# A change to a kernel

A Trainium2 kernel in Tile. Each change is traced through the code before it is run; then its result is given, and at the end why.

## The inputs

From the reference program:

~~~python
D_MODEL = 2048
BATCH = 1
SEQ = 256
DEPTH = 1
GRID_W = 64
CTX_LEN = 256
EPS = 1e-6
ATT_HEADS = 16
ATT_KV_HEADS = 4
ATT_GROUP = ATT_HEADS // ATT_KV_HEADS
ATT_HEAD_DIM = 128
ATT_WIDTH = ATT_HEADS * ATT_HEAD_DIM
ATT_KV_WIDTH = ATT_KV_HEADS * ATT_HEAD_DIM
WINDOW = 128
Q_BLOCK = 128
ROPE_BASE = 10000.0
HG_HEADS = 16
HG_EXPAND = 128
HG_HEAD_V = 128
HG_FDIM = HG_HEADS * HG_EXPAND
HG_VDIM = HG_HEADS * HG_HEAD_V
CHUNK = 64
LB_REST_INIT = 1.5
N_BRANCH = 2
OFF_ATT_Q = 0
OFF_ATT_K = OFF_ATT_Q + ATT_WIDTH
OFF_ATT_V = OFF_ATT_K + ATT_KV_WIDTH
OFF_ATT_G = OFF_ATT_V + ATT_KV_WIDTH
OFF_HG_Q = OFF_ATT_G + ATT_WIDTH
OFF_HG_FF = OFF_HG_Q + HG_FDIM
OFF_HG_FB = OFF_HG_FF + HG_FDIM
OFF_HG_I = OFF_HG_FB + HG_FDIM
OFF_HG_G = OFF_HG_I + HG_VDIM
OFF_MERGE = OFF_HG_G + HG_VDIM
IN_COLS = OFF_MERGE + N_BRANCH * D_MODEL
kernel_name = 'hybrid_hgrn2_swa_sink_block'
_drawn_inputs = setup_inputs
def setup_inputs(seed: int = 0) -> dict:
    key = jax.random.key(seed)
    ks = jax.random.split(key, 17)
    f32 = jnp.float32
    nrm = lambda k, shape: jax.random.normal(k, shape, dtype=f32)
    return {
        'x': nrm(ks[0], (BATCH, SEQ, D_MODEL)),
        'c': nrm(ks[1], (BATCH, D_MODEL)),
        'ctx': nrm(ks[2], (BATCH, CTX_LEN, D_MODEL)),
        'c_ctx': nrm(ks[3], (D_MODEL,)),
        'w_ada': nrm(ks[4], (DEPTH, D_MODEL, 3 * D_MODEL)) * (0.5 * D_MODEL ** -0.5),
        'b_ada': nrm(ks[5], (DEPTH, 3 * D_MODEL)) * 0.02,
        'norm_gain': 1.0 + 0.02 * nrm(ks[6], (DEPTH, D_MODEL)),
        'w_in': nrm(ks[7], (DEPTH, D_MODEL, IN_COLS)) * D_MODEL ** -0.5,
        'b_merge': nrm(ks[8], (DEPTH, N_BRANCH, D_MODEL)) * 0.02,
        'lb_logits_fwd': (0.1 * nrm(ks[9], (DEPTH + 1, HG_FDIM))).at[-1].add(LB_REST_INIT),
        'lb_logits_bwd': (0.1 * nrm(ks[10], (DEPTH + 1, HG_FDIM))).at[-1].add(LB_REST_INIT),
        'hgrn_norm_gain': 1.0 + 0.02 * nrm(ks[11], (DEPTH, HG_VDIM)),
        'w_o_hgrn': nrm(ks[12], (DEPTH, HG_VDIM, D_MODEL)) * HG_VDIM ** -0.5,
        'sink_logits': nrm(ks[13], (DEPTH, ATT_HEADS)) * 0.5,
        'w_o_attn': nrm(ks[14], (DEPTH, ATT_WIDTH, D_MODEL)) * ATT_WIDTH ** -0.5,
        'w_out': nrm(ks[15], (DEPTH, D_MODEL, D_MODEL)) * D_MODEL ** -0.5,
        'final_norm_gain': 1.0 + 0.02 * nrm(ks[16], (D_MODEL,)),
    }
def setup_inputs(seed=0):
    import zlib
    import numpy as np
    out = dict(_drawn_inputs(seed))
    spreads = {}
    factors = {'ctx': 6.502,
     'c_ctx': 3.121,
     'b_ada': 5.965,
     'norm_gain': 8.0,
     'b_merge': 21.596,
     'lb_logits_fwd': 2.936,
     'lb_logits_bwd': 2.984,
     'hgrn_norm_gain': 39.943,
     'sink_logits': 8.0,
     'final_norm_gain': 8.418}
    for name, (base, spread) in spreads.items():
        noise = np.random.default_rng([zlib.crc32(name.encode()), seed]).standard_normal(out[name].shape)
        drawn = base * np.exp(spread * noise) if base else spread * noise
        out[name] = jnp.asarray(drawn.astype(out[name].dtype))
    for name, factor in factors.items():
        out[name] = (out[name] * factor).astype(out[name].dtype)
    return out
~~~

## The kernel

This version passes the check below. Parts that the changes do not touch are left out, as marked.

~~~python
from contextlib import ExitStack
import concourse.bass as bass
import concourse.tile as tile
from concourse import mybir
from concourse._compat import with_exitstack
F32 = mybir.dt.float32
F32R = mybir.dt.float32r
U8 = mybir.dt.uint8
AF = mybir.ActivationFunctionType
ALU = mybir.AluOpType
PSUM = bass.MemoryType.PSUM
P = 128
D = 2048
T = 256
KT = D // P
HD = 128
EPS = 1e-6
NEG = -3.0e38
PRIO = 100000
C_Q, C_K, C_V, C_G = 0, 2048, 2560, 3072
C_HQ, C_FF, C_FB, C_HI, C_HG = 5120, 7168, 9216, 11264, 13312
C_MA, C_MB = 15360, 17408
K_ID = 0
K_COS = 128
K_SIN = K_COS + 2 * HD
K_TRI = K_SIN + 2 * HD
K_END = K_TRI + 2 * P
LEVELS = (1, 2, 4, 8, 16, 32, 64)
@with_exitstack
def block_kernel(ctx: ExitStack, tc: tile.TileContext, x, c, cx, c_ctx, w_ada, b_ada, norm_gain, w_in,
# ... lines 31 to 33 left out
    def pl(name, bufs=1, **kw):
        return tc.tile_pool(name=name, bufs=bufs, **kw)
    base = ctx.enter_context(pl("base"))
    wp = ctx.enter_context(pl("wp"))
    pj = ctx.enter_context(pl("pj", 4, space=PSUM))
    ps = ctx.enter_context(pl("ps", 1, space=PSUM))
    def row_bcast(src, n):
        return bass.AP(src.tensor, src.offset, [[0, P], [1, n]])
    def wload(w, row0, nk, col0, ncol, rp=None):
        raw = (rp or wp).tile([P, 1024], F32, tag="raw", name="raw", bufs=4)
        rv = raw[:, : len(col0) * nk * ncol].rearrange("p (g k c) -> p g k c", g=len(col0), k=nk)
        for g, co in enumerate(col0):
            nc.sync.dma_start(rv[:, g], w[row0: row0 + nk * P, co: co + ncol].rearrange("(k p) c -> p k c", p=P))
        return raw, rv
    def wchunk(w, row0, nk, col0, ncol):
        cl = col0 if isinstance(col0, tuple) else (col0,)
        raw, rv = wload(w, row0, nk, cl, ncol)
        h = wp.tile([P, 1024], F32R, tag="wh", name="wh", bufs=3)
        lo = wp.tile([P, 1024], F32R, tag="wl", name="wl", bufs=3)
        n = len(cl) * nk * ncol
        with tc.high_priority(PRIO):
            act.activation(h[:, :n], raw[:, :n], AF.Copy)
            dve.tensor_tensor(lo[:, :n], raw[:, :n], h[:, :n].bitcast(F32), op=ALU.subtract)
        parts = [(h[:, g * nk * ncol: (g + 1) * nk * ncol].rearrange("p (k c) -> p k c", k=nk),
                  lo[:, g * nk * ncol: (g + 1) * nk * ncol].rearrange("p (k c) -> p k c", k=nk)) for g in range(len(cl))]
        return parts if isinstance(col0, tuple) else parts[0]
    def mm3(o, s, m, first, last):
        pe.matmul(o, s[0], m[0], start=first, stop=False)
        pe.matmul(o, s[0], m[1], start=False, stop=False)
        pe.matmul(o, s[1], m[0], start=False, stop=last)
    def bank(name="pj"):
        return pj.tile([P, 512], F32, tag="pj", name=name)
    def proj_tok(w, col0, src, toks, also=None):
        banks = [bank() for _ in toks]
        for k0 in range(0, KT, 2):
            h, lo = wchunk(w, k0 * P, 2, col0, 512)
            for i, t in enumerate(toks):
                for j in range(2):
                    mm3(banks[i], src(k0 + j, t), (h[:, j, :], lo[:, j, :]), k0 + j == 0, k0 + j == KT - 1)
            if also:
                also(k0)
        return banks
    def proj_col_chunk(banks, ch, k0, ntok, nk=4, j0=0):
        h, lo = ch
        for i in range(2):
            cs = slice(i * P, (i + 1) * P)
            for j in range(j0, j0 + nk):
                kt = k0 + j
                mm3(banks[i][:, :ntok], (h[:, j, cs], lo[:, j, cs]), (xH[:, kt, :ntok], xL[:, kt, :ntok]),
                    kt == 0, kt == KT - 1)
    def proj_col(w, col0, ntok):
        banks = [bank() for _ in range(2)]
        for k0 in range(0, KT, 4):
            proj_col_chunk(banks, wchunk(w, k0 * P, 4, col0, 256), k0, ntok)
        return banks
    cs = base.tile([P, K_END], F32, name="cs")
    ident = cs[:, K_ID: K_ID + P]
    mk = base.tile([P, 8, P], U8, name="mk")
    mhalf = base.tile([P, 8], F32, name="mhalf")
    pool.memset(mhalf, -0.5)
    ones = base.tile([P, P], F32, name="ones")
    pool.memset(ones, 1.0)
    zeros = base.tile([P, T], F32, name="zeros")
    pool.memset(zeros, 0.0)
    xH = base.tile([P, KT, 512], F32R, tag="xH", name="xH")
    xL = base.tile([P, KT, 512], F32R, tag="xL", name="xL")
    bH = base.tile([P, KT, T], F32R, name="bH")
    bL = base.tile([P, KT, T], F32R, name="bL")
    cols = base.tile([P, P], F32, name="cols")
    lbc = base.tile([P, 4, 16], F32, name="lbc")
    turn = [0]
    def alt():
        turn[0] ^= 1
        return f"al{turn[0] + 1}"
    def rstd_of(ss, n, rs):
        w = ss.shape[1]
        pool.tensor_scalar(rs, ss, 1.0 / n, EPS, op0=ALU.mult, op1=ALU.add)
        pool.tensor_tensor(rs, rs, mhalf[:, :w], op=ALU.pow)
    def x_st(kt, t):
        sl = slice(t * P, (t + 1) * P)
        return xH[:, kt, sl], xL[:, kt, sl]
    def ada_unit(u, rp, cT):
        pa = ps.tile([P, 512], F32, tag="al1", name="pa")
        for k0 in range(0, KT, 4):
# ... lines 118 to 121 left out
        part = rp.tile([P, 256], F32, tag="part", name="part", bufs=2)
        act.activation(part, pa[:, :256], AF.Copy)
        tq = ps.tile([P, 512], F32, tag="tp", name="tq")
        for q in range(2):
            pe.transpose(tq[:, q * P: (q + 1) * P], part[:, q * P: (q + 1) * P], ident)
        red = rp.tile([P, 2, 2], F32, tag="red", name="red", bufs=2)
        dve.tensor_reduce(red, tq[:, :256].rearrange("p (q g r) -> p q r g", q=2, g=4)[:, :, 0:2, :],
                          mybir.AxisListType.X, ALU.add)
        return red
    def gate_chunk(acc, g, k0):
        wr = wload(w_ada, k0 * P, 2, (4096 + 512 * g,), 512)[1][:, 0]
        for j in range(2):
            cc = cg[:, k0 + j: k0 + j + 1]
            if k0 + j == 0:
                dve.tensor_scalar(acc, wr[:, j, :], cc, None, op0=ALU.mult)
            else:
                dve.scalar_tensor_tensor(acc, wr[:, j, :], cc, acc, op0=ALU.mult, op1=ALU.add)
    def gate_end(acc, g):
        tq = ps.tile([P, 512], F32, tag="tp", name="tqg")
        for q in range(4):
            pe.transpose(tq[:, q * P: (q + 1) * P], acc[:, q * P: (q + 1) * P], ident)
        red = base.tile([P, 4], F32, tag="redg", name="redg")
        dve.tensor_reduce(red, tq.rearrange("p (q k) -> p q k", q=4), mybir.AxisListType.X, ALU.add)
        gv = gcol[:, 4 * g: 4 * g + 4]
        dve.tensor_tensor(gv, red, gv, op=ALU.add)
    cg = base.tile([P, KT], F32, name="cg")
    gcol = base.tile([P, KT], F32, name="gcol")
    with pl("st", reuse_waits="tile") as st:
        cT = st.tile([P, KT, 32], F32, name="cT")
        rows = st.tile([P, P], F32, name="rows")
        crow = st.tile([48, P], F32, name="crow")
        rv = lambda a: a.rearrange("(r p) -> r p", p=P)
        with tc.high_priority(3 * PRIO):
# ... lines 155 to 158 left out
            csig = st.tile([32, P], F32, name="csig")
            act.activation(csig, crow[:32], AF.Sigmoid)
            dve.tensor_tensor(crow[:32], csig, crow[:32], op=ALU.mult)
            tp = ps.tile([P, 512], F32, tag="tp", name="tp")
# ... lines 163 to 167 left out
        xr = [st.tile([P, D], F32, tag=f"xr{i}", name=f"xr{i}") for i in range(4)]
# ... lines 169 to 174 left out
        tp = ps.tile([P, 512], F32, tag="tp", name="tp")
        pe.transpose(tp[:, :P], rows, ident)
        dve.tensor_copy(cols, tp[:, :P])
        ssx = st.tile([P, 4], F32, name="ssx")
        ssy = st.tile([P, 4, 4], F32, name="ssy")
        rsx = st.tile([P, 4], F32, name="rsx")
        def load_x():
            for i in range(4):
                with tc.high_priority(2 * PRIO):
                    nc.sync.dma_start(xr[i], (x if i < 2 else cx)[(i % 2) * P: (i % 2 + 1) * P, :])
        def scale_x():
            for i in range(4):
                for n in range(4):
                    sq = base.tile([P, 512], F32, tag="sm", name="sq", bufs=2)
                    act.activation(sq, xr[i][:, n * 512: (n + 1) * 512], AF.Square, accum_out=ssy[:, i, n: n + 1])
                dve.tensor_reduce(ssx[:, i: i + 1], ssy[:, i, :], mybir.AxisListType.X, ALU.add)
                rstd_of(ssx[:, i: i + 1], D, rsx[:, i: i + 1])
                dve.tensor_scalar(xr[i], xr[i], rsx[:, i: i + 1], None, op0=ALU.mult)
        mod = st.tile([P, 2, KT, 2], F32, name="mod")
        def modulation(u, s):
            with tc.high_priority(2 * PRIO):
                modulation_(u, s)
        def modulation_(u, s):
            red = ada_unit(8 * s + u, st, cT)
            bcol = cols[:, 16 * s + 2 * u: 16 * s + 2 * u + 2].unsqueeze(2).to_broadcast([P, 2, 2])
            mv = mod[:, s, 2 * u: 2 * u + 2, :]
            dve.tensor_tensor(mv, red, bcol, op=ALU.add)
            if s == 1:
                dve.tensor_scalar(mv, mv, 1.0, None, op0=ALU.add)
                ngc = cols[:, 32 + 2 * u: 34 + 2 * u].unsqueeze(2).to_broadcast([P, 2, 2])
                dve.tensor_tensor(mv, mv, ngc, op=ALU.mult)
        def bounds():
            l4 = cols[:, 48:112].rearrange("p (d r h) -> p d r h", d=2, r=2)
            lm = st.tile([P, 2, 16], F32, name="lm")
            le = st.tile([P, 2, 2, 16], F32, name="le")
# ... lines 210 to 217 left out
            mkf = wp.tile([P, 1024], F32, tag="raw", name="mkf", bufs=4)
# ... lines 219 to 224 left out
        first = [(bank(), bank()), (bank(), bank()),
                 tuple(ps.tile([P, 512], F32, tag=tg, name="pf") for tg in ("o", "al2"))]
        for u in range(8):
# ... lines 228 to 235 left out
            for kt in range(2 * u, 2 * u + 2):
                tk = ps.tile([P, 512], F32, tag="tp", name="tk")
                for i in range(4):
                    pe.transpose(tk[:, i * P: (i + 1) * P], xr[i][:, kt * P: (kt + 1) * P], ident)
                xm = base.tile([P, 512], F32, tag="sm", name="xm", bufs=2)
                for i in range(2):
                    ts_ = slice(i * T, (i + 1) * T)
                    dve.tensor_scalar(xm[:, ts_], tk[:, ts_], mod[:, 1, kt, i: i + 1], mod[:, 0, kt, i: i + 1],
                                      op0=ALU.mult, op1=ALU.add)
                act.activation(xH[:, kt, :], xm, AF.Copy)
                dve.tensor_tensor(xL[:, kt, :], xm, xH[:, kt, :].bitcast(F32), op=ALU.subtract)
            proj_col_chunk(first[0], ch[0], 2 * u, 512, 2)
            proj_col_chunk(first[1], ch[1], 2 * u, 512, 2)
            proj_col_chunk(first[2], ch2, 4 * (u // 2), 512, 2, 2 * (u % 2))
    with pl("hg", reuse_waits="tile") as hp:
        def forget(banks, d, h0, F):
            for i in range(2):
                sg = base.tile([P, 512], F32, tag="sm", name="sg", bufs=2)
                act.activation(sg, banks[i], AF.Sigmoid)
                dve.tensor_scalar(F[:, i, :], sg, lbc[:, 2 + d, h0 + i: h0 + i + 1],
                                  lbc[:, d, h0 + i: h0 + i + 1], op0=ALU.mult, op1=ALU.add)
        def pair(g, p, v, vc, gate, F, banks_q):
            h0 = 4 * g + 2 * p
            hs = slice(2 * p * HD, (2 * p + 2) * HD)
            A = hp.tile([P, 4, 512], F32, tag="A", name="A")
            E = hp.tile([P, 2, 2, T], F32, tag="AT", name="E")
            qT = hp.tile([P, 512], F32, tag="qT", name="qT")
            ksum = hp.tile([P, 512], F32, tag="ksum", name="ksum")
            def v3(ap):
                return ap.rearrange("p (h t) -> p h t", h=2)
            for d in range(2):
                act.activation(v3(A[:, 3 * d, :]), F[d][:, :, 0:T], AF.Identity, scale=-1.0, bias=1.0)
# ... lines 268 to 277 left out
            wT = hp.tile([P, 8, P], F32, tag="TT", name="wT")
            for d in range(2):
                tw = ps.tile([P, 512], F32, tag="tp", name="tw")
# ... lines 281 to 284 left out
            S = hp.tile([P, 2, 2, HD], F32, tag="S", name="S")
            sb = ps.tile([P, 512], F32, tag=alt(), name="sb")
# ... lines 287 to 293 left out
            for i in range(2):
                sg = base.tile([P, 512], F32, tag="sm", name="sgq", bufs=2)
# ... lines 296 to 300 left out
            AT = hp.tile([P, 8, P], F32, tag="AT", name="AT")
            dg = ps.tile([P, 512], F32, tag=alt(), name="dg")
# ... lines 303 to 306 left out
            TT = hp.tile([P, 1024], F32, tag="TT", name="TT")
# ... lines 308 to 310 left out
            def mix(a0, da, t0, nt, b):
                return bass.AP(Af.tensor, Af.offset + a0 * 512 + t0,
                               [pst, [2 * b, nt // (2 * b)], [da * 512 + b, 2], [1, b]])
            b = 1
            while b <= 128:
                al = ps.tile([P, 512], F32, tag=alt(), name="al")
                if b < 128:
                    Km = hp.tile([P, 512], F32, tag="Km", name="Km", bufs=2)
# ... lines 319 to 361 left out
            ob = ps.tile([P, 2, 2, HD], F32, tag="o", name="ob")
# ... lines 363 to 372 left out
            ss = hp.tile([P, 4], F32, tag="ss", name="ss", bufs=2)
            rs = hp.tile([P, 4], F32, tag="rs", name="rs", bufs=2)
            ot = hp.tile([P, 2, 2, HD], F32, tag="ot", name="ot")
# ... lines 376 to 384 left out
            to = ps.tile([P, 2, 2, HD], F32, tag="tp", name="to")
# ... lines 386 to 394 left out
        for g in range(4):
            for p in range(2):
                h0 = 4 * g + 2 * p
                F = [None if h0 == 2 and d == 0 else
                     hp.tile([P, 2, 512], F32, tag=f"F{d}", name=f"F{d}", bufs=2 - d) for d in range(2)]
                if g == 0 and p == 0:
                    F1 = hp.tile([P, 2, 512], F32, tag="F0", name="F1", bufs=2)
# ... lines 402 to 410 left out
                if p == 0:
                    acc = hp.tile([P, 512], F32, tag="acc", name="acc")
                    bv = proj_tok(w_in, C_HI + 512 * g, x_st, range(4), lambda k0: gate_chunk(acc, g, k0))
                    v = hp.tile([P, 2, 512], F32, tag="v", name="v")
                    vc = hp.tile([P, 2, 512], F32, tag="vc", name="vc")
                    for t in range(4):
                        act.activation((v if t < 2 else vc)[:, t % 2, :], bv[t], AF.Copy)
                    gate_end(acc, g)
                    bg = proj_tok(w_in, C_HG + 512 * g, x_st, range(2))
                    gate = hp.tile([P, 2, 512], F32, tag="gate", name="gate")
                    for t in range(2):
                        sg = base.tile([P, 512], F32, tag="sm", name="sgg", bufs=2)
                        act.activation(sg, bg[t], AF.Sigmoid)
                        dve.tensor_tensor(gate[:, t, :], bg[t], sg, op=ALU.mult)
                banks_q = proj_col(w_in, C_HQ + h0 * HD, T)
                pair(g, p, v, vc, gate, F, banks_q)
    def b_st(kt, t):
        sl = slice(t * P, (t + 1) * P)
        return bH[:, kt, sl], bL[:, kt, sl]
    mg = ctx.enter_context(pl("mg", reuse_waits="tile"))
    y = mg.tile([P, 2, D], F32, name="y")
    def merge_gate(col0, n, row):
        bm = proj_tok(w_in, col0 + n * 512, x_st, range(2))
        bb = base.tile([P, 512], F32, tag="bb", name="bb", bufs=2)
        nc.scalar.dma_start(bb, row_bcast(b_merge[row: row + 1, n * 512: (n + 1) * 512], 512))
        res = []
        for t in range(2):
            sg = base.tile([P, 512], F32, tag="sm", name="sm", bufs=2)
            dve.tensor_tensor(sg, bm[t], bb, op=ALU.add)
            act.activation(sg, sg, AF.Sigmoid)
            res.append(sg)
        return res
    for n in range(4):
        sg = merge_gate(C_MA, n, 0)
        by = proj_tok(w_oh, n * 512, b_st, range(2))
        for t in range(2):
            dve.tensor_tensor(y[:, t, n * 512: (n + 1) * 512], by[t], sg[t], op=ALU.mult)
    with pl("at", reuse_waits="tile") as at:
        kT = at.tile([P, 4, 512], F32, name="kT")
        va = at.tile([P, 4, 512], F32, name="va")
        sk = at.tile([P, 16], F32, name="sk")
        nc.scalar.dma_start(sk, row_bcast(sink, 16))
        def rope(dst, src, t):
            cos = cs[:, K_COS + t * HD: K_COS + (t + 1) * HD].unsqueeze(1).to_broadcast([P, 4, HD])
            dve.tensor_tensor(dst, src.rearrange("p (h d) -> p h d", h=4), cos, op=ALU.mult)
            tmp = base.tile([P, 4, 2, 2, 32], F32, tag="bb", name="rt", bufs=2)
            sv = src.rearrange("p (h a s d) -> p h a s d", h=4, a=2, s=2)
            sn = cs[:, K_SIN + t * HD: K_SIN + (t + 1) * HD].rearrange("p (a s d) -> p a s d", a=2, s=2)
            for s in range(2):
                dve.tensor_tensor(tmp[:, :, :, s, :], sv[:, :, :, 1 - s, :],
                                  sn[:, :, s, :].unsqueeze(1).to_broadcast([P, 4, 2, 32]), op=ALU.mult)
            tf = tmp.rearrange("p h a s d -> p h (a s d)")
            dve.tensor_tensor(dst, dst, tf, op=ALU.add)
        bk = proj_tok(w_in, C_K, x_st, range(4))
        for t in range(4):
            kr = at.tile([P, 4, HD], F32, tag="qr", name="kr", bufs=2)
            if t < 2:
                rope(kr, bk[t], t)
            else:
                act.activation(kr, bk[t].rearrange("p (h d) -> p h d", h=4), AF.Copy)
            tk = ps.tile([P, 512], F32, tag="tp", name="tkk")
            for j in range(4):
                pe.transpose(tk[:, j * P: (j + 1) * P], kr[:, j, :], ident)
            act.activation(kT[:, :, t * P: (t + 1) * P], tk.rearrange("p (j t) -> p j t", j=4), AF.Copy)
        bv = proj_tok(w_in, C_V, x_st, range(4))
        for t in range(4):
            act.activation(va[:, t, :], bv[t], AF.Copy)
        for j in range(4):
            bq = proj_tok(w_in, C_Q + 512 * j, x_st, range(2))
            qT = at.tile([P, 2, 4, P], F32, tag="qT", name="qTa", bufs=2)
            for t in range(2):
                qr = at.tile([P, 4, HD], F32, tag="qr", name="qr", bufs=2)
                rope(qr, bq[t], t)
                tk = ps.tile([P, 512], F32, tag="tp", name="tkq")
                for i in range(4):
                    pe.transpose(tk[:, i * P: (i + 1) * P], qr[:, i, :], ident)
                act.activation(qT[:, t, :, :].rearrange("p h t -> p (h t)"), tk, AF.Copy, scale=HD ** -0.5)
            bg = proj_tok(w_in, C_G + 512 * j, x_st, range(2))
            ga = at.tile([P, 2, 512], F32, tag="ga", name="ga")
            for t in range(2):
                sg = base.tile([P, 512], F32, tag="sm", name="sga", bufs=2)
                act.activation(sg, bg[t], AF.Sigmoid)
                dve.tensor_tensor(ga[:, t, :], bg[t], sg, op=ALU.mult)
            for t in range(2):
                ob = ps.tile([P, 4, HD], F32, tag="o", name="oba")
                mx = at.tile([P, 4, 4], F32, tag="mx", name="mx", bufs=2)
                tri = cs[:, K_TRI + t * P: K_TRI + (t + 1) * P]
                for i in range(4):
                    h = 4 * j + i
                    s_ = ps.tile([P, 512], F32, tag=alt(), name="s")
                    pe.matmul(s_, qT[:, t, i, :], kT[:, j, :], start=True, stop=True)
                    mt = s_[:, (1 - t) * P: (2 - t) * P]
                    dve.tensor_tensor(mt, mt, tri, op=ALU.add)
                    dve.tensor_reduce(mx[:, 0, i: i + 1], s_, mybir.AxisListType.X, ALU.max)
                    dve.tensor_scalar(mx[:, 1, i: i + 1], mx[:, 0, i: i + 1], sk[:, h: h + 1], -1.0,
                                      op0=ALU.max, op1=ALU.mult)
                    pr = base.tile([P, 512], F32, tag="sm", name="pr", bufs=2)
                    act.activation(pr, s_, AF.Exp, bias=mx[:, 1, i: i + 1], accum_out=mx[:, 2, i: i + 1])
                    tk = ps.tile([P, 512], F32, tag="tp", name="tkp")
                    for q in range(4):
                        pe.transpose(tk[:, q * P: (q + 1) * P], pr[:, q * P: (q + 1) * P], ident)
                    pT = at.tile([P, 4, P], F32, tag="pT", name="pT", bufs=2)
                    dve.tensor_copy(pT.rearrange("p a b -> p (a b)"), tk)
                    for q in range(4):
                        pe.matmul(ob[:, i, :], pT[:, q, :], va[:, q, j * HD: (j + 1) * HD], start=q == 0, stop=q == 3)
                dve.tensor_tensor(mx[:, 3, :], mx[:, 1, :], sk[:, 4 * j: 4 * j + 4], op=ALU.add)
                act.activation(mx[:, 3, :], mx[:, 3, :], AF.Exp)
                dve.tensor_tensor(mx[:, 2, :], mx[:, 2, :], mx[:, 3, :], op=ALU.add)
                dve.reciprocal(mx[:, 2, :], mx[:, 2, :])
                br = base.tile([P, 4, HD], F32, tag="bb", name="br", bufs=2)
                for i in range(4):
                    dve.scalar_tensor_tensor(br[:, i, :], ob[:, i, :], mx[:, 2, i: i + 1],
                                             ga[:, t, i * HD: (i + 1) * HD], op0=ALU.mult, op1=ALU.mult)
                tk = ps.tile([P, 4, HD], F32, tag="tp", name="tkb")
                for i in range(4):
                    pe.transpose(tk[:, i, :], br[:, i, :], ident)
                ht = bH[:, 4 * j: 4 * j + 4, t * P: (t + 1) * P]
                act.activation(ht, tk, AF.Copy)
                dve.tensor_tensor(bL[:, 4 * j: 4 * j + 4, t * P: (t + 1) * P], tk, ht.bitcast(F32), op=ALU.subtract)
    fp = ctx.enter_context(pl("fp", reuse_waits="tile"))
    yH = fp.tile([P, KT, T], F32R, name="yH")
    yL = fp.tile([P, KT, T], F32R, name="yL")
    for n in range(4):
        sg = merge_gate(C_MB, n, 1)
        by = proj_tok(w_oa, n * 512, b_st, range(2))
        for t in range(2):
            yt = fp.tile([P, 512], F32, tag="yt", name="yt", bufs=2)
            dve.tensor_tensor(yt, by[t], sg[t], op=ALU.mult)
            yv = y[:, t, n * 512: (n + 1) * 512]
            dve.tensor_tensor(yv, yv, yt, op=ALU.add)
            tk = ps.tile([P, 4, P], F32, tag="tp", name="tky")
            for i in range(4):
                pe.transpose(tk[:, i, :], y[:, t, (4 * n + i) * P: (4 * n + i + 1) * P], ident)
            hv = yH[:, 4 * n: 4 * n + 4, t * P: (t + 1) * P]
            act.activation(hv, tk, AF.Copy)
            dve.tensor_tensor(yL[:, 4 * n: 4 * n + 4, t * P: (t + 1) * P], tk, hv.bitcast(F32), op=ALU.subtract)
    def y_st(kt, t):
        sl = slice(t * P, (t + 1) * P)
        return yH[:, kt, sl], yL[:, kt, sl]
    x1 = base.tile([P, 6144], F32, tag="xH", name="x1")
    xv = x1[:, :4096].rearrange("p (t d) -> p t d", t=2)
    gt = x1[:, 4096:6144]
    fg = base.tile([P, D], F32, tag="xL", name="fg")
    nc.scalar.dma_start(fg, row_bcast(fin_gain, D))
    nc.scalar.dma_start(xv, x.rearrange("(t p) d -> p t d", p=P))
    for n in range(4):
        pg = ps.tile([P, 512], F32, tag="o", name="pg")
        dg = base.tile([P, 4, P], F32, tag="bb", name="dgm", bufs=2)
        for q in range(4):
            dve.tensor_scalar(dg[:, q, :], ident, gcol[:, 4 * n + q: 4 * n + q + 1], None, op0=ALU.mult)
        pe.matmul(pg, ones, dg.rearrange("p q c -> p (q c)"), start=True, stop=True)
        act.activation(gt[:, n * 512: (n + 1) * 512], pg, AF.Copy)
    ssf = fp.tile([P, 2, 4], F32, name="ssf")
    for n in range(4):
        ns = slice(n * 512, (n + 1) * 512)
        bo = proj_tok(w_out, n * 512, y_st, range(2))
        for t in range(2):
            ht = fp.tile([P, 512], F32, tag="yt", name="ht", bufs=2)
            dve.tensor_tensor(ht, bo[t], gt[:, ns], op=ALU.mult)
            dve.tensor_tensor(xv[:, t, ns], xv[:, t, ns], ht, op=ALU.add)
            sq = base.tile([P, 512], F32, tag="sm", name="fsq", bufs=2)
            act.activation(sq, xv[:, t, ns], AF.Square, accum_out=ssf[:, t, n: n + 1])
    rsf = fp.tile([P, 2], F32, name="rsf")
    for t in range(2):
        tot = fp.tile([P, 1], F32, tag="tot", name="tot", bufs=2)
        dve.tensor_reduce(tot, ssf[:, t, :], mybir.AxisListType.X, ALU.add)
        rstd_of(tot, D, rsf[:, t: t + 1])
        for n in range(4):
            ns = slice(n * 512, (n + 1) * 512)
            dve.scalar_tensor_tensor(xv[:, t, ns], xv[:, t, ns], rsf[:, t: t + 1], fg[:, ns], op0=ALU.mult, op1=ALU.mult)
        nc.sync.dma_start(out[t * P: (t + 1) * P, :], xv[:, t, :])
def _constants():
    import numpy as np
    cst = np.zeros((P, K_END), np.float32)
    cst[:, K_ID: K_ID + P] = np.eye(P, dtype=np.float32)
    tok = np.arange(T)
    row, col = (tok // 64).astype(np.float32), (tok % 64).astype(np.float32)
    inv = (1.0 / (np.float32(10000.0) ** (np.arange(0, 64, 2, dtype=np.float32) / np.float32(64)))).astype(np.float32)
    ar, ac = row[:, None] * inv[None], col[:, None] * inv[None]
    ang = np.concatenate([ar, ar, ac, ac], axis=-1).astype(np.float32)
    sign = np.repeat(np.array([-1, 1, -1, 1], np.float32), 32)
    cos, sin = np.cos(ang), np.sin(ang) * sign
    for t in range(2):
        cst[:, K_COS + t * HD: K_COS + (t + 1) * HD] = cos[t * P: (t + 1) * P]
        cst[:, K_SIN + t * HD: K_SIN + (t + 1) * HD] = sin[t * P: (t + 1) * P]
    i, j = np.arange(P)[:, None], np.arange(P)[None, :]
    cst[:, K_TRI: K_TRI + P] = np.where(i >= j, 0.0, NEG)
    cst[:, K_TRI + P: K_TRI + 2 * P] = np.where(j >= i, 0.0, NEG)
    msk = np.zeros((P, 8, P), np.float32)
    for n, b in enumerate(LEVELS):
        msk[:, n] = (i // (2 * b) == j // (2 * b)) & (i // b != j // b)
    return cst, msk.reshape(P, 8 * P)
def kernel(**inputs):
# ... lines 604 to 618 left out
    for name, v in ins.items():
        v = np.ascontiguousarray(v)
        arrays[f"in_{name}_dram"] = v
        args.append(nc.dram_tensor(f"in_{name}_dram", v.shape, mybir.dt.from_np(v.dtype), kind="ExternalInput").ap())
    args.append(nc.dram_tensor("out_0_dram", (T, D), F32, kind="ExternalOutput").ap())
# ... lines 624 to 628 left out
~~~

## The check

Each version is built for the chip and then run in the instruction-level simulator with its race detector on. The run must end, and the outputs must be finite and agree with the reference within bounds. A version can fail by a data race, a semaphore race, a deadlock, NaN or inf, wrong values, a read of memory that it has not written, or a refusal by the build. The simulator fills memory that was never written with NaN and refuses most reads of bytes that still belong to an earlier tile. Tile gives a tile its slot at its first write; tiles of one tag take their slots in the order in which the code first writes them, while other ready work may be reordered; a deadlock over slots is found when the kernel is built. The race detector takes semaphore waits and drains, with what follows from them, as order. Queue order serves between TensorE's matmuls and transposes, except in the row-tile case below; on another engine it does not order a compute instruction's write after an earlier compute instruction's read, whatever the distance. It also counts as data races, when nothing orders them, two engines on one PSUM bank and 32-partition quadrant, reads included; two matmuls from different row tiles of one tiling mode into one bank and quadrant; and two Pool instructions in which different Q7 cores both read or both write the same 16 partitions, the cores being counted from each operand's start partition. A wait on an engine's compute instruction covers its earlier compute instructions. Most reads of SBUF or PSUM bytes last written under another tensor's name are refused, padding included.

## Change 1, to the kernel above

~~~diff
--- before.py
+++ after.py
@@ -63,7 +63,7 @@
         pe.matmul(o, s[1], m[0], start=False, stop=last)
     def bank(name="pj"):
         return pj.tile([P, 512], F32, tag="pj", name=name)
-    def proj_tok(w, col0, src, toks, also=None):
+    def proj_tok_g(w, col0, src, toks, also=None):
         banks = [bank() for _ in toks]
         for k0 in range(0, KT, 2):
             h, lo = wchunk(w, k0 * P, 2, col0, 512)
@@ -72,7 +72,15 @@
                     mm3(banks[i], src(k0 + j, t), (h[:, j, :], lo[:, j, :]), k0 + j == 0, k0 + j == KT - 1)
             if also:
                 also(k0)
+            yield
         return banks
+    def proj_tok(*a):
+        g = proj_tok_g(*a)
+        while True:
+            try:
+                next(g)
+            except StopIteration as e:
+                return e.value
     def proj_col_chunk(banks, ch, k0, ntok, nk=4, j0=0):
         h, lo = ch
         for i in range(2):
@@ -93,8 +101,6 @@
     pool.memset(mhalf, -0.5)
     ones = base.tile([P, P], F32, name="ones")
     pool.memset(ones, 1.0)
-    zeros = base.tile([P, T], F32, name="zeros")
-    pool.memset(zeros, 0.0)
     xH = base.tile([P, KT, 512], F32R, tag="xH", name="xH")
     xL = base.tile([P, KT, 512], F32R, tag="xL", name="xL")
     bH = base.tile([P, KT, T], F32R, name="bH")
@@ -248,6 +254,8 @@
             proj_col_chunk(first[1], ch[1], 2 * u, 512, 2)
             proj_col_chunk(first[2], ch2, 4 * (u // 2), 512, 2, 2 * (u % 2))
     with pl("hg", reuse_waits="tile") as hp:
+        zeros = hp.tile([P, T], F32, name="zeros")
+        pool.memset(zeros, 0.0)
         def forget(banks, d, h0, F):
             for i in range(2):
                 sg = base.tile([P, 512], F32, tag="sm", name="sg", bufs=2)
@@ -428,28 +436,37 @@
         sl = slice(t * P, (t + 1) * P)
         return bH[:, kt, sl], bL[:, kt, sl]
     mg = ctx.enter_context(pl("mg", reuse_waits="tile"))
-    y = mg.tile([P, 2, D], F32, name="y")
-    def merge_gate(col0, n, row):
-        bm = proj_tok(w_in, col0 + n * 512, x_st, range(2))
+    y = [mg.tile([P, 2, 512], F32, name=f"y{n}") for n in range(4)]
+    def merge_gate(bm, n, row, dst):
         bb = base.tile([P, 512], F32, tag="bb", name="bb", bufs=2)
-        nc.scalar.dma_start(bb, row_bcast(b_merge[row: row + 1, n * 512: (n + 1) * 512], 512))
-        res = []
+        nc.sync.dma_start(bb, row_bcast(b_merge[row: row + 1, n * 512: (n + 1) * 512], 512))
         for t in range(2):
-            sg = base.tile([P, 512], F32, tag="sm", name="sm", bufs=2)
-            dve.tensor_tensor(sg, bm[t], bb, op=ALU.add)
-            act.activation(sg, sg, AF.Sigmoid)
-            res.append(sg)
-        return res
-    for n in range(4):
-        sg = merge_gate(C_MA, n, 0)
+            dve.tensor_tensor(dst[:, t, :], bm[t], bb, op=ALU.add)
+            act.activation(dst[:, t, :], dst[:, t, :], AF.Sigmoid)
+    def part_a(n):
         by = proj_tok(w_oh, n * 512, b_st, range(2))
         for t in range(2):
-            dve.tensor_tensor(y[:, t, n * 512: (n + 1) * 512], by[t], sg[t], op=ALU.mult)
-    with pl("at", reuse_waits="tile") as at:
-        kT = at.tile([P, 4, 512], F32, name="kT")
-        va = at.tile([P, 4, 512], F32, name="va")
+            dve.tensor_tensor(y[n][:, t, :], by[t], y[n][:, t, :], op=ALU.mult)
+    for n in range(4):
+        merge_gate(proj_tok(w_in, C_MA + n * 512, x_st, range(2)), n, 0, y[n])
+        if n == 2:
+            part_a(0)
+    for n in range(1, 4):
+        part_a(n)
+    XH, XL = xH[:, :, T:], xL[:, :, T:]
+    def k_mov(j):
+        return XH[:, 2 * j: 2 * j + 2, :], XL[:, 2 * j: 2 * j + 2, :]
+    def v_st(kt, j):
+        r, co = 8 + 2 * kt + j // 2, (j % 2) * HD
+        return XH[:, r, co: co + HD], XL[:, r, co: co + HD]
+    def split(dh, dl, src, **kw):
+        act.activation(dh, src, AF.Copy, **kw)
+        dve.tensor_tensor(dl, src, dh.bitcast(F32), op=ALU.subtract)
+    sgb = {}
+    at = ctx.enter_context(pl("at", reuse_waits="tile"))
+    with tc.manual_schedule(engines={mybir.EngineType.PE}):
         sk = at.tile([P, 16], F32, name="sk")
-        nc.scalar.dma_start(sk, row_bcast(sink, 16))
+        nc.sync.dma_start(sk, row_bcast(sink, 16))
         def rope(dst, src, t):
             cos = cs[:, K_COS + t * HD: K_COS + (t + 1) * HD].unsqueeze(1).to_broadcast([P, 4, HD])
             dve.tensor_tensor(dst, src.rearrange("p (h d) -> p h d", h=4), cos, op=ALU.mult)
@@ -462,123 +479,176 @@
             tf = tmp.rearrange("p h a s d -> p h (a s d)")
             dve.tensor_tensor(dst, dst, tf, op=ALU.add)
         bk = proj_tok(w_in, C_K, x_st, range(4))
+        kr = at.tile([P, 4, 4, HD], F32, tag="pTH", name="kr")
         for t in range(4):
-            kr = at.tile([P, 4, HD], F32, tag="qr", name="kr", bufs=2)
             if t < 2:
-                rope(kr, bk[t], t)
+                rope(kr[:, t], bk[t], t)
             else:
-                act.activation(kr, bk[t].rearrange("p (h d) -> p h d", h=4), AF.Copy)
-            tk = ps.tile([P, 512], F32, tag="tp", name="tkk")
-            for j in range(4):
-                pe.transpose(tk[:, j * P: (j + 1) * P], kr[:, j, :], ident)
-            act.activation(kT[:, :, t * P: (t + 1) * P], tk.rearrange("p (j t) -> p j t", j=4), AF.Copy)
+                act.activation(kr[:, t], bk[t].rearrange("p (h d) -> p h d", h=4), AF.Copy)
         bv = proj_tok(w_in, C_V, x_st, range(4))
         for t in range(4):
-            act.activation(va[:, t, :], bv[t], AF.Copy)
+            rows = slice(8 + 2 * t, 10 + 2 * t)
+            split(XH[:, rows, :], XL[:, rows, :], bv[t].rearrange("p (r c) -> p r c", r=2))
+        def keys():
+            for t in range(4):
+                tk = ps.tile([P, 512], F32, tag="tp", name="tkk")
+                for j in range(4):
+                    pe.transpose(tk[:, j * P: (j + 1) * P], kr[:, t, j, :], ident)
+                dst = [X[:, t // 2: 8: 2, (t % 2) * P: (t % 2 + 1) * P] for X in (XH, XL)]
+                split(dst[0], dst[1], tk.rearrange("p (j t) -> p j t", j=4))
+                yield
+        def group_in(j, st):
+            bq = yield from proj_tok_g(w_in, C_Q + 512 * j, x_st, range(2))
+            qr = []
+            for t in range(2):
+                qr.append(base.tile([P, 4, HD], F32, tag="sm", name="qr", bufs=2))
+                rope(qr[t], bq[t], t)
+            st["q"] = [at.tile([P, 2, 4, P], F32R, tag=tg, name=tg, bufs=2) for tg in ("qTH", "qTL")]
+            st["g"] = at.tile([P, 4, T], F32, tag="ga", name="ga", bufs=2)
+            for hf in range(2):
+                bg = [bank() for _ in range(2)]
+                for k0 in range(0, KT, 4):
+                    proj_col_chunk(bg, wchunk(w_in, k0 * P, 4, C_G + 512 * j + 256 * hf, 256), k0, T)
+                    yield
+                    if hf == 0 and k0 in (0, 8):
+                        t = k0 // 8
+                        tk = ps.tile([P, 512], F32, tag="tp", name="tkq")
+                        for i in range(4):
+                            pe.transpose(tk[:, i * P: (i + 1) * P], qr[t][:, i, :], ident)
+                        qh, ql = [X[:, t].rearrange("p h t -> p (h t)") for X in st["q"]]
+                        act.activation(qh, tk, AF.Copy, scale=HD ** -0.5)
+                        dve.scalar_tensor_tensor(ql, tk, HD ** -0.5, qh.bitcast(F32), op0=ALU.mult, op1=ALU.subtract)
+                for i in range(2):
+                    sg = base.tile([P, 512], F32, tag="bb", name="sga", bufs=2)
+                    act.activation(sg[:, :T], bg[i][:, :T], AF.Sigmoid)
+                    dve.tensor_tensor(st["g"][:, 2 * hf + i, :], bg[i][:, :T], sg[:, :T], op=ALU.mult)
+        def attend(j, st):
+            kH, kL = k_mov(j)
+            prs = {}
+            pT = None
+            for s_ in range(9):
+                if s_ < 8:
+                    t, i = s_ // 4, s_ % 4
+                    h = 4 * j + i
+                    sc = ps.tile([P, 512], F32, tag=alt(), name="sc")
+                    q = [X[:, t, i, :] for X in st["q"]]
+                    mm3(sc.rearrange("p (a k) -> p a k", a=2), q, (kH, kL), True, True)
+                    mt = sc[:, (1 - t) * P: (2 - t) * P]
+                    tri = cs[:, K_TRI + t * P: K_TRI + (t + 1) * P]
+                    mx = at.tile([P, 4], F32, tag="mx", name="mx", bufs=4)
+                    dve.tensor_tensor(mt, mt, tri, op=ALU.add)
+                    dve.tensor_reduce(mx[:, 0:1], sc, mybir.AxisListType.X, ALU.max)
+                    dve.tensor_scalar(mx[:, 1:2], mx[:, 0:1], sk[:, h: h + 1], -1.0, op0=ALU.max, op1=ALU.mult)
+                    pr = base.tile([P, 512], F32, tag="sm", name="pr", bufs=2)
+                    act.activation(pr, sc, AF.Exp, bias=mx[:, 1:2], accum_out=mx[:, 2:3])
+                    act.activation(mx[:, 3:4], sk[:, h: h + 1], AF.Exp, bias=mx[:, 1:2])
+                    dve.tensor_tensor(mx[:, 2:3], mx[:, 2:3], mx[:, 3:4], op=ALU.add)
+                    dve.reciprocal(mx[:, 2:3], mx[:, 2:3])
+                    dve.tensor_scalar(pr, pr, mx[:, 2:3], None, op0=ALU.mult)
+                    prs[s_] = pr
+                yield
+                if s_ >= 1:
+                    t, i = (s_ - 1) // 4, (s_ - 1) % 4
+                    if i == 0:
+                        pT = [at.tile([P, 4, 4, P], F32R, tag=tg, name=tg) for tg in ("pTH", "pTL")]
+                    tk = ps.tile([P, 4, P], F32, tag="tp", name="tkp")
+                    for q in range(4):
+                        pe.transpose(tk[:, q, :], prs[s_ - 1][:, q * P: (q + 1) * P], ident)
+                    split(pT[0][:, :, i, :], pT[1][:, :, i, :], tk)
+                    yield
+                    if i == 3:
+                        ob = ps.tile([P, 512], F32, tag="o", name="oba")
+                        for kt in range(4):
+                            mm3(ob, v_st(kt, j), [X[:, kt].rearrange("p h t -> p (h t)") for X in pT], kt == 0, kt == 3)
+                        br = base.tile([P, 4, P], F32, tag="bb", name="br", bufs=2)
+                        dve.tensor_tensor(br, ob.rearrange("p (h t) -> p h t", h=4), st["g"][:, :, t * P: (t + 1) * P],
+                                          op=ALU.mult)
+                        hs = slice(4 * j, 4 * j + 4)
+                        split(bH[:, hs, t * P: (t + 1) * P], bL[:, hs, t * P: (t + 1) * P], br)
+        def run(g):
+            for _ in g:
+                pass
+        def weave(g, filler, n):
+            for _ in g:
+                for _ in range(n):
+                    next(filler, None)
+            run(filler)
+        def gates_b(n):
+            sgb[n] = yield from proj_tok_g(w_in, C_MB + n * 512, x_st, range(2))
+        st = {}
+        weave(keys(), group_in(0, st), 2)
         for j in range(4):
-            bq = proj_tok(w_in, C_Q + 512 * j, x_st, range(2))
-            qT = at.tile([P, 2, 4, P], F32, tag="qT", name="qTa", bufs=2)
-            for t in range(2):
-                qr = at.tile([P, 4, HD], F32, tag="qr", name="qr", bufs=2)
-                rope(qr, bq[t], t)
-                tk = ps.tile([P, 512], F32, tag="tp", name="tkq")
-                for i in range(4):
-                    pe.transpose(tk[:, i * P: (i + 1) * P], qr[:, i, :], ident)
-                act.activation(qT[:, t, :, :].rearrange("p h t -> p (h t)"), tk, AF.Copy, scale=HD ** -0.5)
-            bg = proj_tok(w_in, C_G + 512 * j, x_st, range(2))
-            ga = at.tile([P, 2, 512], F32, tag="ga", name="ga")
-            for t in range(2):
-                sg = base.tile([P, 512], F32, tag="sm", name="sga", bufs=2)
-                act.activation(sg, bg[t], AF.Sigmoid)
-                dve.tensor_tensor(ga[:, t, :], bg[t], sg, op=ALU.mult)
-            for t in range(2):
-                ob = ps.tile([P, 4, HD], F32, tag="o", name="oba")
-                mx = at.tile([P, 4, 4], F32, tag="mx", name="mx", bufs=2)
-                tri = cs[:, K_TRI + t * P: K_TRI + (t + 1) * P]
-                for i in range(4):
-                    h = 4 * j + i
-                    s_ = ps.tile([P, 512], F32, tag=alt(), name="s")
-                    pe.matmul(s_, qT[:, t, i, :], kT[:, j, :], start=True, stop=True)
-                    mt = s_[:, (1 - t) * P: (2 - t) * P]
-                    dve.tensor_tensor(mt, mt, tri, op=ALU.add)
-                    dve.tensor_reduce(mx[:, 0, i: i + 1], s_, mybir.AxisListType.X, ALU.max)
-                    dve.tensor_scalar(mx[:, 1, i: i + 1], mx[:, 0, i: i + 1], sk[:, h: h + 1], -1.0,
-                                      op0=ALU.max, op1=ALU.mult)
-                    pr = base.tile([P, 512], F32, tag="sm", name="pr", bufs=2)
-                    act.activation(pr, s_, AF.Exp, bias=mx[:, 1, i: i + 1], accum_out=mx[:, 2, i: i + 1])
-                    tk = ps.tile([P, 512], F32, tag="tp", name="tkp")
-                    for q in range(4):
-                        pe.transpose(tk[:, q * P: (q + 1) * P], pr[:, q * P: (q + 1) * P], ident)
-                    pT = at.tile([P, 4, P], F32, tag="pT", name="pT", bufs=2)
-                    dve.tensor_copy(pT.rearrange("p a b -> p (a b)"), tk)
-                    for q in range(4):
-                        pe.matmul(ob[:, i, :], pT[:, q, :], va[:, q, j * HD: (j + 1) * HD], start=q == 0, stop=q == 3)
-                dve.tensor_tensor(mx[:, 3, :], mx[:, 1, :], sk[:, 4 * j: 4 * j + 4], op=ALU.add)
-                act.activation(mx[:, 3, :], mx[:, 3, :], AF.Exp)
-                dve.tensor_tensor(mx[:, 2, :], mx[:, 2, :], mx[:, 3, :], op=ALU.add)
-                dve.reciprocal(mx[:, 2, :], mx[:, 2, :])
-                br = base.tile([P, 4, HD], F32, tag="bb", name="br", bufs=2)
-                for i in range(4):
-                    dve.scalar_tensor_tensor(br[:, i, :], ob[:, i, :], mx[:, 2, i: i + 1],
-                                             ga[:, t, i * HD: (i + 1) * HD], op0=ALU.mult, op1=ALU.mult)
-                tk = ps.tile([P, 4, HD], F32, tag="tp", name="tkb")
-                for i in range(4):
-                    pe.transpose(tk[:, i, :], br[:, i, :], ident)
-                ht = bH[:, 4 * j: 4 * j + 4, t * P: (t + 1) * P]
-                act.activation(ht, tk, AF.Copy)
-                dve.tensor_tensor(bL[:, 4 * j: 4 * j + 4, t * P: (t + 1) * P], tk, ht.bitcast(F32), op=ALU.subtract)
-    fp = ctx.enter_context(pl("fp", reuse_waits="tile"))
-    yH = fp.tile([P, KT, T], F32R, name="yH")
-    yL = fp.tile([P, KT, T], F32R, name="yL")
-    for n in range(4):
-        sg = merge_gate(C_MB, n, 1)
+            nxt = {}
+            if j < 3:
+                weave(attend(j, st), group_in(j + 1, nxt), 1)
+            else:
+                def fill():
+                    yield from gates_b(0)
+                    sg0 = at.tile([P, 2, 512], F32, tag="ga", name="sgb", bufs=2)
+                    merge_gate(sgb[0], 0, 1, sg0)
+                    sgb[0] = sg0
+                    yield from gates_b(1)
+                weave(attend(j, st), fill(), 1)
+            st = nxt
+    xv = [at.tile([P, D], F32, tag=tg, name="xv") for tg in ("pTH", "pTL")]
+    fg = [at.tile([P, 1024], F32, tag="qTH", name="fg", bufs=2) for _ in range(2)]
+    gt = [at.tile([P, 1024], F32, tag="qTL", name="gt", bufs=2) for _ in range(2)]
+    for t in range(2):
+        nc.sync.dma_start(xv[t], x[t * P: (t + 1) * P, :])
+        nc.sync.dma_start(fg[t], row_bcast(fin_gain[t * 1024: (t + 1) * 1024], 1024))
+    def part_b(n):
         by = proj_tok(w_oa, n * 512, b_st, range(2))
         for t in range(2):
-            yt = fp.tile([P, 512], F32, tag="yt", name="yt", bufs=2)
-            dve.tensor_tensor(yt, by[t], sg[t], op=ALU.mult)
-            yv = y[:, t, n * 512: (n + 1) * 512]
-            dve.tensor_tensor(yv, yv, yt, op=ALU.add)
+            yt = base.tile([P, 512], F32, tag="sm", name="yt", bufs=2)
+            dve.tensor_tensor(yt, by[t], sgb[n][:, t, :], op=ALU.mult)
+            dve.tensor_tensor(y[n][:, t, :], y[n][:, t, :], yt, op=ALU.add)
             tk = ps.tile([P, 4, P], F32, tag="tp", name="tky")
             for i in range(4):
-                pe.transpose(tk[:, i, :], y[:, t, (4 * n + i) * P: (4 * n + i + 1) * P], ident)
-            hv = yH[:, 4 * n: 4 * n + 4, t * P: (t + 1) * P]
-            act.activation(hv, tk, AF.Copy)
-            dve.tensor_tensor(yL[:, 4 * n: 4 * n + 4, t * P: (t + 1) * P], tk, hv.bitcast(F32), op=ALU.subtract)
+                pe.transpose(tk[:, i, :], y[n][:, t, i * P: (i + 1) * P], ident)
+            ks = slice(4 * n, 4 * n + 4)
+            split(XH[:, ks, t * P: (t + 1) * P], XL[:, ks, t * P: (t + 1) * P], tk)
+    for n in range(4):
+        part_b(n)
+        if n < 3:
+            sgn = at.tile([P, 2, 512], F32, tag="ga", name="sgb", bufs=2)
+            merge_gate(sgb[n + 1], n + 1, 1, sgn)
+            sgb[n + 1] = sgn
+        if n < 2:
+            sgb[n + 2] = proj_tok(w_in, C_MB + (n + 2) * 512, x_st, range(2))
     def y_st(kt, t):
         sl = slice(t * P, (t + 1) * P)
-        return yH[:, kt, sl], yL[:, kt, sl]
-    x1 = base.tile([P, 6144], F32, tag="xH", name="x1")
-    xv = x1[:, :4096].rearrange("p (t d) -> p t d", t=2)
-    gt = x1[:, 4096:6144]
-    fg = base.tile([P, D], F32, tag="xL", name="fg")
-    nc.scalar.dma_start(fg, row_bcast(fin_gain, D))
-    nc.scalar.dma_start(xv, x.rearrange("(t p) d -> p t d", p=P))
+        return XH[:, kt, sl], XL[:, kt, sl]
     for n in range(4):
         pg = ps.tile([P, 512], F32, tag="o", name="pg")
         dg = base.tile([P, 4, P], F32, tag="bb", name="dgm", bufs=2)
         for q in range(4):
             dve.tensor_scalar(dg[:, q, :], ident, gcol[:, 4 * n + q: 4 * n + q + 1], None, op0=ALU.mult)
         pe.matmul(pg, ones, dg.rearrange("p q c -> p (q c)"), start=True, stop=True)
-        act.activation(gt[:, n * 512: (n + 1) * 512], pg, AF.Copy)
-    ssf = fp.tile([P, 2, 4], F32, name="ssf")
+        act.activation(gt[n // 2][:, (n % 2) * 512: (n % 2 + 1) * 512], pg, AF.Copy)
+    ssf = at.tile([P, 2, 4], F32, name="ssf")
     for n in range(4):
         ns = slice(n * 512, (n + 1) * 512)
+        nh = slice((n % 2) * 512, (n % 2 + 1) * 512)
         bo = proj_tok(w_out, n * 512, y_st, range(2))
         for t in range(2):
-            ht = fp.tile([P, 512], F32, tag="yt", name="ht", bufs=2)
-            dve.tensor_tensor(ht, bo[t], gt[:, ns], op=ALU.mult)
-            dve.tensor_tensor(xv[:, t, ns], xv[:, t, ns], ht, op=ALU.add)
+            ht = base.tile([P, 512], F32, tag="bb", name="ht", bufs=2)
+            dve.tensor_tensor(ht, bo[t], gt[n // 2][:, nh], op=ALU.mult)
+            dve.tensor_tensor(xv[t][:, ns], xv[t][:, ns], ht, op=ALU.add)
             sq = base.tile([P, 512], F32, tag="sm", name="fsq", bufs=2)
-            act.activation(sq, xv[:, t, ns], AF.Square, accum_out=ssf[:, t, n: n + 1])
-    rsf = fp.tile([P, 2], F32, name="rsf")
+            act.activation(sq, xv[t][:, ns], AF.Square, accum_out=ssf[:, t, n: n + 1])
+            dve.tensor_tensor(xv[t][:, ns], xv[t][:, ns], fg[n // 2][:, nh], op=ALU.mult)
+    rsf = at.tile([P, 2], F32, name="rsf")
     for t in range(2):
-        tot = fp.tile([P, 1], F32, tag="tot", name="tot", bufs=2)
+        tot = at.tile([P, 1], F32, tag="tot", name="tot", bufs=2)
         dve.tensor_reduce(tot, ssf[:, t, :], mybir.AxisListType.X, ALU.add)
         rstd_of(tot, D, rsf[:, t: t + 1])
-        for n in range(4):
-            ns = slice(n * 512, (n + 1) * 512)
-            dve.scalar_tensor_tensor(xv[:, t, ns], xv[:, t, ns], rsf[:, t: t + 1], fg[:, ns], op0=ALU.mult, op1=ALU.mult)
-        nc.sync.dma_start(out[t * P: (t + 1) * P, :], xv[:, t, :])
+        for n in range(2):
+            ns = slice(n * 1024, (n + 1) * 1024)
+            if n == 0:
+                dve.tensor_scalar(xv[t][:, ns], xv[t][:, ns], rsf[:, t: t + 1], None, op0=ALU.mult)
+            else:
+                act.activation(xv[t][:, ns], xv[t][:, ns], AF.Copy, scale=rsf[:, t: t + 1])
+            (nc.sync if n == 0 else nc.scalar).dma_start(out[t * P: (t + 1) * P, ns], xv[t][:, ns])
 def _constants():
     import numpy as np
     cst = np.zeros((P, K_END), np.float32)
~~~

### Trace

1. The hunks, in order.
 - `proj_tok` becomes generator `proj_tok_g` plus a draining wrapper (PSUM tag `pj`, 4 banks).
 - `zeros` (1 KiB) moves from `base` to `hp`.
 - `y` becomes four 4 KiB tiles; `merge_gate` takes banks and writes `dst`; `part_a` is moved partly behind later gates.
 - K and V move into `XH`/`XL`, the token half 256..511 of `xH`/`xL`.
 - Attention becomes woven generators under `manual_schedule` for PE, with tags `pTH`, `pTL`, `qTH`, `qTL`, `ga`, `mx`, `sm`, `bb`.
 - `fp` disappears: `xv`, `fg`, `gt` reuse `at` tags and the split y goes into `XH`/`XL`.
 - The final gain is folded in earlier, and the output leaves in halves.

2. Generator semantics. `proj_tok` calls `next` until `StopIteration` and returns `e.value`, the banks. The `also` callback still runs per `k0`, before the yield. The name `st`, rebound later, is used by closures such as `modulation_`, whose tracing ends before the rebinding. Closed.

3. Is `zeros` read before `hp` opens? No printed line reads it; parts of `pair`, `bounds` and `ada_unit` are left out, so its reader cannot be named. Inside `hp` its memset is the first statement, ahead of every `pair` call.

4. SBUF space in bytes, final phase.
 - `base`: cs 3584, mk 1024, mhalf 32, ones 512, xH and xL 65536, bH and bL 32768, cols 512, lbc 256, sm 4096, bb 4096, redg 32, cg and gcol 128, giving 112576.
 - `wp`: 16384 + 12288 + 12288 = 40960, giving 153536.
 - `mg`: 16384, giving 169920.
 - `at`: pTH 8192, pTL 8192, qTH 2×4096, qTL 2×4096, ga 2×4096 = 40960; sk 64, mx 128, ssf, rsf and tot about 128. Total about 211200.
 - The Trainium skill's SBUF page gives about 208 KiB usable on trn2, 212992. The margin is near 1.8 KB on the printed tiles. In the `hg` phase the 1024 bytes only change pools, so that sum is unchanged.

5. PSUM: `pj` 4, plus `al1`, `al2`, `tp`, `o`: eight banks, as the PSUM page allows.

6. Does K or V overwrite context tokens still needed? `bk` and `bv` are the last projections over `range(4)`. The V split writes rows 8..15 after `bv` has accumulated through kt 15; the K split writes rows 0..7 in `keys`, later still. C_Q, C_G and C_MB read columns below 256. The overlaps are in one named tile, so Tile draws the write-after-read edges.

7. Layouts. For t=3, `t // 2: 8: 2` gives rows 1, 3, 5, 7, columns 128..255; `k_mov(j)` takes rows 2j and 2j+1, so key order is blocks 0, 1, 2, 3. V for t=2 goes to rows 12, 13; `v_st(2, 3)` gives row 13, column 128, which is V column 384, head 3. Stationary V `[keys, 128]` with moving pT `[keys, (h t) 512]` gives ob `[d, (h t)]`. The gate made by `proj_col_chunk` is `[d, head, token]`, so `br` matches, and `bH` rows 4j..4j+3 are the same kt as before. Correct.

8. Softmax. `mx1 = -max(max, sink)`; `mx2` is the exp sum, then the sink's exp in `mx3` is added, inverted and applied to `pr`. Each read column has been written. The mask is still `(1 - t)`. Same mathematics; q, k, p and v use hi/lo pairs with three products. `mm3(..., True, True)` starts only on its first matmul, so accumulation holds.

9. Can `sm` (2 slots) deadlock with `qr` woven among `pr`? PE is in traced order.
 - Fillers 1..8 are C_Q chunks. Filler 9 follows the transposes of pr3; pr4 is live. It writes qr0 (pr3's slot, free) and qr1 (no slot free yet: pr4 and qr0 hold both).
 - Next PE work: ob, sc5, then filler 10 with the qr0 transposes and the bg chunk, then the pr4 transposes.
 - sc5 needs sc3's bank, already read by exp. The qr0 transposes need `rope(qr[0])`. The bg chunk needs its weights. qr0 is released first and qr1 written into its slot; then pr4 is released and pr5 takes pr4's slot.
 - pr6 needs qr1's slot; filler 12 transposes qr1 after sc6, before the pr5 transposes. pr7 takes pr5's slot.

10. Step 9 would form a cycle if VectorE kept traced order: `rope(qr[1])` would stand before filler 9's `lo` subtract, on which its gate chunk, and so the qr0 transposes behind it on PE, wait. But only PE is in `manual_schedule`; other ready VectorE work may pass the blocked write, and wchunk is at high priority. No first-write order ties `wl` or `ql` to `sm`. The cycle does not close.

11. `bb` (2 slots): rt0, rt1, br, sga. br needs rt0 released, which only qr0's rope requires; sga at filler 13 needs rt1, done after the qr0 transposes. `pj`: bq 2 and bg 2; hf=1's bg takes bq's banks, read by rope before then. First use with `keys` has no `pr` competing.

12. `ga`: group 3's gate and sg0 share two slots; sg0 takes group 2's slot, whose `attend` is over. sgn1 takes group 3's after attend(3); the rest alternate. `gates_b(1)` holds two banks through `part_b(0)`, which uses the other two; `merge_gate` frees them before `sgb[2]`. `pTH` passes from kr to pT after all key transposes, then to xv.

13. PSUM sharing: in `split` the VectorE read needs `dh`, so it follows ScalarE. `ql` likewise reads `qh`; the gate product reads `sg`; exp follows the VectorE reductions of `sc`. No unordered pair on a bank.

14. Tail: `part_b` writes y into `XH` rows 4n..4n+3 after attend(3); `y_st` reads all 16. `fg[n // 2][:, nh]` and `gt` index the right halves. Squares read `xv` before the gain multiplies it, and Tile orders that write. The rsf scale then gives x·rstd·gain. Copy with a per-partition scale fits the ScalarE page, which takes pointer scale with any table. The 1-D shape of `fin_gain` is built in left-out lines.

15. No fault follows from the printed lines. The riskiest access is qr1's first write into qr0's `sm` slot, closed by the qr0 transposes, which PE reaches without needing qr1. The tight SBUF total is second. The forecast is a pass, with a slot deadlock the main remaining risk.

Verdict before the run: it passes the check (chance of passing: 77 in 100).

### Result

The version passed the check.

## Why change 1 passed

A near version deadlocked:

~~~text
DeadlockException: Deadlock detected!
Tile ga_9631 (needed by I-9831, InstTensorTensor from kernel.py::523) is waiting for a slot of tag 'ga' (without tag= or offset=, a tile's tag is its name) of pool 'at' (bufs=1); all of that tag's slots are held by ga_9100.
Tile sga_9985 (needed by I-9986, InstActivation from kernel.py::522) is waiting for a slot of tag 'bb' of pool 'base' (bufs=2); all of that tag's slots are held by sga_9829, sga_9832.
Tile wh_10117 (needed by I-10119, InstActivation from kernel.py::55) is waiting for a slot of tag 'wh' (without tag= or offset=, a tile's tag is its name) of pool 'wp' (bufs=3); all of that tag's slots are held by wh_10026, wh_10058, wh_10085.
[cut]
~~~

From that version to this one (the hunks that bear on the fault; 7 others are left out):

~~~diff
--- before.py
+++ after.py
@@ -504,5 +505,5 @@
                 rope(qr[t], bq[t], t)
             st["q"] = [at.tile([P, 2, 4, P], F32R, tag=tg, name=tg, bufs=2) for tg in ("qTH", "qTL")]
-            st["g"] = at.tile([P, 4, T], F32, tag="ga", name="ga")
+            st["g"] = at.tile([P, 4, T], F32, tag="ga", name="ga", bufs=2)
             for hf in range(2):
                 bg = [bank() for _ in range(2)]
~~~

The easiest place to break is the gate tile. `group_in(j + 1, nxt)` writes its `st["g"]` while `attend(j, st)` still has to read the current one in its last `br`. `weave` with n=1 gives `attend` 17 yields and `group_in` 16, so both halves of the next gate are traced before that last `br`. What keeps it right is `tag="ga", name="ga", bufs=2`: the new gate takes the other slot.

The near version had no `bufs=2` there. Its message says `ga_9631` waits for the slot held by `ga_9100`, and `sga_9985` waits for tag `bb`, held by `sga_9829` and `sga_9832`. Those two are the hf=0 sigmoids, whose products must write `ga_9631`; `sga_9985` is likely the first of hf=1. The last `br` also has tag `bb` and is written after the hf=1 sigmoids. Tiles of one tag are first written in code order (the check's stated rule), so `br` cannot overtake them. `ga_9100` is then never released: a cycle. The `wh_10117` wait is likely downstream.

With two slots the hf=0 products run, `bb` drains, and `br` follows. The deadlock was found in building, so it has no program.

On a chip. No chip run of this version is shown, and a pass in the simulator leaves that open.

The trace in hindsight. Step 12 came nearest: it counted two `ga` slots, but for group 3 and `sg0`. It did not ask whether the next group's gate waits on the last `br`. Step 11 listed `bb` as "rt0, rt1, br, sga" and stopped before the hf=1 sigmoids and the second `br`, the part where the near version locked. The forecast of a pass thus rested partly on the slot reasoning of steps 9 and 10, which is about `sm` and leaves this loop out.

Step 9 is false in "Next PE work: ob, sc5": filler 9 itself issues the hf=0, k0=0 gate chunk before its yield, so that chunk comes first. Step 4's 211200 recounts correctly.

The pass settles the slot deadlock and the fit in SBUF. Step 3 rested on left-out lines.

To carry over. When a generator for the next group is woven into the current one, check each tile that the current group reads last: if the next group writes the same tag earlier in code order, one slot can close a cycle through another shared tag such as `bb`.
